# A change to a kernel

A Trainium2 kernel in raw Bass. Each change is traced through the code before it is run; then its result is given, and at the end why.

## The inputs

From the reference program:

~~~python
D_MODEL = 1024
BATCH = 1
SEQ = 256
DEPTH = 2
GRID_W = 64
CTX_LEN = 256
D_MIX = D_MODEL
HEAD_DIM = 64
CONV_CH = D_MIX // 4
CONV_K = 3
ATT_HEADS = D_MIX // 2 // HEAD_DIM
ATT_KV_HEADS = 2
ATT_GROUP = ATT_HEADS // ATT_KV_HEADS
WINDOW = 128
BLOCK = 128
GLA_HEADS = D_MIX // 4 // HEAD_DIM
GLA_DK = HEAD_DIM
GLA_DV = HEAD_DIM
GLA_RANK = 16
GLA_NORMALIZER = 16.0
GLA_CHUNK = 32
D_FF = ((8 * D_MODEL + 3 * 256 - 1) // (3 * 256)) * 256
N_MOD = 6
ROPE_BASE = 10000.0
EPS = 1e-6
COL_SIZES = (CONV_CH, CONV_CH, CONV_CH,
             ATT_HEADS * HEAD_DIM, ATT_KV_HEADS * HEAD_DIM, ATT_KV_HEADS * HEAD_DIM,
             GLA_HEADS * GLA_DK, GLA_HEADS * GLA_DK, GLA_HEADS * GLA_DV, GLA_HEADS * GLA_DV,
             2 * GLA_RANK)
N_IN = sum(COL_SIZES)
COL_SPLITS = tuple(int(v) for v in np.cumsum(COL_SIZES)[:-1])
N_MEM = 256
MLSTM_HEADS = 4
MLSTM_HEAD_DIM = D_MODEL // 16
MLSTM_WIDTH = MLSTM_HEADS * MLSTM_HEAD_DIM
MLSTM_CHUNK = 64
MLSTM_CONV = 4
def setup_inputs(seed=0):
    out = dict(first_inputs(seed))
    for name, value in second_inputs(seed + 1).items():
        if name != "x":
            out[name + "_2"] = value
    return out
def setup_inputs(seed=0):
    import zlib
    import numpy as np
    out = dict(_drawn_inputs(seed))
    spreads = {}
    factors = {'attn_sink': 3.886,
     'gla_norm_g': 3.989,
     'mlstm_b_i_2': 51.435,
     'conf_ln_b_2': 3.094,
     'norm_xattn_w_2': 3.54,
     'norm_final_w_2': 8.481,
     'mlstm_norm_w_2': 3.621}
    for name, (base, spread) in spreads.items():
        noise = np.random.default_rng([zlib.crc32(name.encode()), seed]).standard_normal(out[name].shape)
        drawn = base * np.exp(spread * noise) if base else spread * noise
        out[name] = __import__('jax').numpy.asarray(drawn.astype(out[name].dtype))
    for name, factor in factors.items():
        out[name] = (out[name] * factor).astype(out[name].dtype)
    return out
~~~

## The kernel

This version passes the check below. Parts that the changes do not touch are left out, as marked.

~~~python
from contextlib import ExitStack
import numpy as np
import concourse.bass as bass
from concourse import mybir
F32 = mybir.dt.float32
F32R = mybir.dt.float32r
U8 = mybir.dt.uint8
ALU = mybir.AluOpType
ACT = mybir.ActivationFunctionType
AX = mybir.AxisListType
P = 128
D = 1024
KT = D // P
T = 256
# ... lines 15 to 24 left out
AHEAD = 2
FFN_PIECES = FT + 2 * FT // 4
MOD_PIECES = 6 * D // 256
EARLY = 8
# ... lines 29 to 34 left out
    for layer in range(DEPTH):
# ... lines 36 to 38 left out
    for layer in range(DEPTH):
# ... lines 40 to 49 left out
for _name, _w in (("mean", P), ("pair", 2), ("ident", P), ("head_mean", P), ("tri", P), ("tri_r", P), ("ones", P),
# ... lines 51 to 55 left out
WINDOWS = (MOD_PIECES, 2 * MOD_PIECES - EARLY - MOD_PIECES)
# ... lines 57 to 60 left out
def stream_kinds():
    return (["mod"] * EARLY + ["split"] * FIRST_SPLITS[0] + ["mod"] * WINDOWS[0]
# ... lines 63 to 68 left out
def build(nc, A, y_out):
    with ExitStack() as ctx:
# ... lines 71 to 79 left out
        hT = sb("hT", [P, KT, 2 * T])
        h_lo = sb("h_lo", [P, KT, 2 * T], F32R, over="hT")
# ... lines 82 to 103 left out
        bank = [psum[:, i, :] for i in range(8)]
        Zt = Z[:, :].rearrange("p (f n) -> p f n", n=2 * T)
        hflat = hT[:, :, :].rearrange("p a b -> p (a b)")
        mixflat = mixT[:, :, :].rearrange("p a b -> p (a b)")
        def const(name, lo=0, hi=None):
            a, b = CONST[name]
            return cst[:, a + lo:(b if hi is None else a + hi)]
        def v(name, layer=0, lo=0, hi=None):
# ... lines 112 to 114 left out
        def sem(name):
            if name not in sems:
                sems[name] = ctx.enter_context(nc.semaphore(name))
            return sems[name]
        def await_next(e, name, n=1):
            k = seen[e.engine, name] = seen.get((e.engine, name), 0) + n
            e.wait_ge(sem(name), k)
        def base(e, name):
            return seen.get((e.engine, name), 0)
        def advance(e, name, n):
            seen[e.engine, name] = base(e, name) + n
# ... lines 126 to 150 left out
        def split_ahead(e, who, more=1, it=0, upto=None):
            wanted[who] = wanted.get(who, AHEAD) + more
            end = wanted[who] if upto is None else min(wanted[who], upto)
            for s in range(splits.get(who, 0), end):
                n = split_place(s)
                raw, hi, lo = ring[:, n % SLOTS, :], ring_hi[:, s % SPLITS, :], ring_lo[:, n % SLOTS, :]
                if who == "act":
                    e.wait_ge(sem(f"piece_in_{n % SLOTS}"), 16 * (n // SLOTS + 1) + it * (16 * LOOP // SLOTS))
                    if s >= SPLITS:
                        e.wait_ge(sem("piece_used"), split_place(s - SPLITS) + 1 + it * LOOP)
                    e.activation(hi, raw, ACT.Copy).then_inc(sem("piece_rounded"), 1)
                else:
                    e.wait_ge(sem("piece_rounded"), s + 1 + it * LOOP)
                    e.tensor_tensor(lo, raw, hi.bitcast(F32), ALU.subtract).then_inc(sem("piece_split"), 1)
            splits[who] = end
        def mm(pe, *args, last_of=None, **kw):
            ins = pe.matmul(*args, **kw)
            if last_of:
                ins.then_inc(sem(last_of), 1)
            elif stream["release"]:
                ins.then_inc(sem("piece_used"), 1)
                stream["release"] = False
            return ins
# ... lines 174 to 177 left out
        def pe_products(pe, groups, ready, who=None, late=None, at=range(4), inside=lambda k: None, before=lambda g: None):
# ... lines 179 to 181 left out
            def term(g, k):
# ... lines 183 to 185 left out
                for i, (w, a) in enumerate(((hi, 0), (hi, 1), (lo, 0))):
                    last = k == len(terms) - 1 and i == 2
                    mm(pe, bank[at[g % 4]][:, 0:n], stationary(w, a), moving(w, a), start=k == 0 and i == 0, stop=last,
                       last_of=f"product_in_{whose(g, who)}" if last else None)
                if k == len(terms) - 1 and (g + 1 == len(groups) or groups[g + 1][4] == "new"):
                    stream["release"] = True
            for g, group in enumerate(groups):
# ... lines 193 to 201 left out
                for k in range(len(group[0])):
                    if g == front - 1:
                        inside(k)
                        await_next(pe, ready)
                        for first in range(g):
                            term(first, k)
# ... lines 208 to 212 left out
        def take_products(e, me, groups, who=None, between=lambda g: None, upto=None, at=range(4)):
            for g, (_, rows_, n, evs, held) in enumerate(groups):
                if held == "new":
                    split_ahead(e, me, upto=upto)
                if whose(g, who) != me:
                    advance(e, f"product_out_{whose(g, who)}", 1)
# ... lines 219 to 238 left out
                        e.wait_ge(sem("product_out_act"), count)
# ... lines 240 to 257 left out
            return res
        def token_major(outs, first=0, lo=0, n=256, held="new"):
            res = []
            for i, out in enumerate(outs):
                t0 = (first + i) * P
                wide = 256 if lo == 0 else n
                terms = [((lambda _, p, k=k, t0=t0: h(p, k, t0, t0 + P)),
                          (lambda w, _, k=k: w[:, k * 256 + lo:k * 256 + lo + wide])) for k in range(KT)]
# ... lines 266 to 275 stand in the diff
                if k == tiles[0]:
                    await_next(pe, "squares_summed")
                else:
                    pe.wait_ge(sem("squared"), sq + k + 1)
                mm(pe, bank[b][:, n0:n1], const("mean"), hT[:, k, n0:n1], start=k == tiles[0], stop=k == tiles[-1],
                   last_of=last_of if k == tiles[-1] else None)
            advance(pe, "squared", KT)
        def act_square(act, k, n0, n1, gains=None):
            ins = act.activation(hT[:, k, n0:n1], xT[:, k, n0:n1], ACT.Square)
            if gains:
                ins = act.activation(hT[:, k, T:2 * T], xT[:, k, n0:n1], ACT.Square, scale=gains(k))
            ins.then_inc(sem("squared"), 1)
        def act_squares(act, n0, n1):
            for k in range(KT):
                act_square(act, k, n0, n1)
        def dve_sum_squares(dve, k, n0, n1, last):
            dve.wait_ge(sem("squared"), base(dve, "squared") + k + 1)
            ins = dve.tensor_tensor(hT[:, k, n0:n1], hT[:, k - 1, n0:n1], hT[:, k, n0:n1], ALU.add)
            if last:
                ins.then_inc(sem("squares_summed"), 1)
            else:
                link(dve, ins)
# ... lines 298 to 305 left out
        def dve_sum_residual(n):
            def step(dve, g):
                for k in {3: (1,), 5: (2, 3), 6: (4, 5)}.get(g, ()):
                    dve_sum_squares(dve, k, 0, n, k == 5)
                if g == KT - 1:
                    advance(dve, "squared", KT)
            return step
        def act_rms(act, b, n0, n1):
            await_next(act, "mean_square")
            rs = mixT[:, 0, n0:n1]
            link(act, act.activation(rs, bank[b][:, n0:n1], ACT.Ln, bias=EPS))
            act.activation(rs, rs, ACT.Exp, scale=-0.5).then_inc(sem("inverse_rms"), 1)
        def act_apply_tile(act, segments, k):
            await_next(act, "normed")
            for a, b, gain, shift, rs in segments:
                hi, z = a_hi[:, k, a:b], hT[:, k, a:b]
# ... lines 322 to 326 left out
        def dve_norm_tile(dve, segments, k):
            for a, b, gain, shift, rs in segments:
                ins = dve.scalar_tensor_tensor(hT[:, k, a:b], xT[:, k, a:b], gain(k), rs, ALU.mult, ALU.mult)
            ins.then_inc(sem("normed"), 1)
        def dve_rest_tile(dve, segments, k, ready):
            await_next(dve, "h_rounded")
            for a, b, gain, shift, rs in segments:
                hi, lo, z = a_hi[:, k, a:b].bitcast(F32), h_lo[:, k, a:b], hT[:, k, a:b]
                if shift is None:
                    ins = dve.tensor_tensor(lo, z, hi, ALU.subtract)
                else:
                    ins = dve.scalar_tensor_tensor(lo, z, shift(k), hi, ALU.add, ALU.subtract)
            ins.then_inc(sem(ready), 1)
# ... lines 340 to 350 stand in the diff
                if first <= g < first + KT:
                    act_apply_tile(act, [segment], g - first)
            return step
        def dve_later_half(dve, segment, first):
            def step(g):
                if first <= g < first + KT:
                    dve_norm_tile(dve, [segment], g - first)
                if first < g <= first + KT:
                    dve_rest_tile(dve, [segment], g - first - 1, "late_split")
            return step
        rs_last = hT[:, 0, T:2 * T]
        def pe_last_norm(pe, pre):
            for k in range(KT):
                if k % 2 == 0:
                    pe.wait_ge(sem("last_squared"), 4 * (pre == "o") + k // 2 + 1)
                mm(pe, bank[2][:, 0:T], const("mean"), hT[:, k, 0:T], start=k == 0, stop=k == KT - 1,
                   last_of="last_mean" if k == KT - 1 else None)
        def act_last_norm(act, pre):
            act.preload_act_table_set("natural_log")
            for b in range(4):
                act.wait_ge(sem(pre + "_x_added"), N_EXP * 4 + b + 1)
                act.activation(hT[:, 2 * b:2 * b + 2, 0:T], xT[:, 2 * b:2 * b + 2, 0:T], ACT.Square)\
# ... lines 373 to 376 left out
        def dve_last_norm(dve, pre):
            dve.wait_ge(sem("last_root"), 1 + (pre == "o"))
            for k in range(KT):
                ins = dve.scalar_tensor_tensor(hT[:, k, 0:T], xT[:, k, 0:T], v("final2", 0, k, k + 1), rs_last,
# ... lines 381 to 399 left out
        def pe_ffn(pe, run, off=0, ready="h_split", between=lambda f: None):
            def up(w, f, half, k):
                for i, (wp, ap) in enumerate(THREE):
                    last = k == KT - 1 and i == 2
                    mm(pe, ups(run)[2 * (f % 2) + half][:, 0:T], w[wp][:, k * 256 + half * P:k * 256 + (half + 1) * P],
                       h(ap, k, off, off + T), start=k == 0 and i == 0, stop=last,
                       last_of="up" if last and half else None)
# ... lines 407 to 421 left out
            for q in range(2 * FT):
# ... lines 423 to 427 left out
                for d in range(4):
                    for i, (wp, ap) in enumerate(THREE):
                        last = f == FT - 1 and i == 2
                        mm(pe, downs(run, half)[d][:, 0:T], w[wp][:, (q % 4) * 512 + d * P:(q % 4) * 512 + (d + 1) * P],
                           hid(f, ap), start=f == 0 and i == 0, stop=last, last_of="down" if last else None)
                if q % 4 == 3:
                    stream["release"] = True
        def act_ffn(act, run, off, gains=None, between=lambda f: None):
            act.preload_act_table_set("silu_and_others")
            for f in range(FT + 1):
                if f < FT:
                    split_ahead(act, "act")
# ... lines 440 to 449 left out
            for j in range(FT // 2):
                split_ahead(act, "act")
# ... lines 452 to 456 left out
        def dve_ffn(dve, run, off, gains, upto=4, n1=None, between=lambda f: None):
            n1 = off + T if n1 is None else n1
            for f in range(FT + 1):
                if f < FT:
                    split_ahead(dve, "dve")
# ... lines 462 to 469 left out
            for j in range(FT // 2):
                split_ahead(dve, "dve")
                if j == FT // 4 + 1:
                    for k in range(1, 4):
                        dve_sum_squares(dve, k, off, n1, k + 1 == upto)
# ... lines 475 to 481 left out
            for k in range(4, upto):
                dve_sum_squares(dve, k, off, n1, k + 1 == upto)
            advance(dve, "squared", KT)
        BUF, TURN, MIX = 3, 2, 3
        def s_buf(pair, i, e):
            b = 2 * (i % BUF) + e
            return hflat[:, b * 514:(b + 1) * 514] if pair["sinks"] else hT[:, b, 0:T]
# ... lines 489 to 495 left out
        def pe_attention(pe, pairs, between=lambda i: None):
# ... lines 497 to 499 left out
            for i in range(n + MIX):
                if i < n:
# ... lines 502 to 506 left out
                    for j in range(len(p["scores"][0])):
                        for e in range(2):
                            l, r, m = p["scores"][e][j]
                            last = j == len(p["scores"][0]) - 1
                            mm(pe, bank[(6 if p["apart"] else 0) + e][:, 0:m], l, r, start=j == 0, stop=last,
                               last_of=("decays_in" if p["apart"] else "scores") if last else None)
                    if i >= 1 and p["apart"]:
                        pe.wait_ge(sem("scores_read"), s_rd + 2 * i)
                    for e in range(2 if p["apart"] else 0):
                        l, r = p["apart"][e]
                        mm(pe, bank[e][:, 0:p["nk"]], l, r, start=True, stop=True, last_of="scores")
                if 0 <= i - TURN < n:
# ... lines 519 to 521 left out
                    for e in range(2):
                        pe.wait_ge(sem("probs"), p_rdy + 2 * j + e + 1)
                        for b in range(p["nk"] // P):
                            ins = pe.transpose(bank[2 + e][:, b * P:(b + 1) * P],
                                               s_buf(p, j, e)[:, b * P:(b + 1) * P], const("ident"))
                        ins.then_inc(sem("turned"), 1)
                if i >= MIX:
# ... lines 529 to 536 left out
                    for b, e in turns:
                        rows_, at = p["place"][e]
                        mm(pe, bank[4 + j % 2][rows_, at], p["v"][e][b], pt_buf(p, j, e)[:, b * P:(b + 1) * P],
                           start=b == 0, stop=b == nb - 1, last_of="mixed" if (b, e) == turns[-1] else None)
                between(i)
            advance(pe, "scores_read", 2 * n)
            advance(pe, "probs", 2 * n)
            advance(pe, "probs_turned", 2 * n)
            advance(pe, "heads_out", n)
            advance(pe, "neg_max", n)
        def act_attention(act, pairs, between=lambda i: None):
# ... lines 548 to 580 left out
            advance(act, "neg_max", n)
            advance(act, "turned", 2 * n)
            advance(act, "mixed", n)
            if pairs[0]["sinks"]:
                advance(act, "sink_put", 2 * n)
        def dve_attention(dve, pairs, between=lambda i: None):
# ... lines 587 to 629 left out
            advance(dve, "scores", 2 * n)
            advance(dve, "exps", 2 * n)
            advance(dve, "turned", 2 * n)
        def pool_sinks(pool, pairs, after):
# ... lines 634 to 642 left out
            advance(pool, "turned", 2 * len(pairs))
# ... lines 644 to 673 left out
        def pe_mod_piece(pe, m):
# ... lines 675 to 677 left out
            for k in range(KT):
                q = slice(k % 4 * 32, k % 4 * 32 + 32)
                mm(pe, bank[6 + m % 2][q, 0:256], c_mat[:, k, :], w[:, k * 256:(k + 1) * 256], start=k < 4, stop=k >= 4,
                   last_of="mod_sums" if k == KT - 1 else None)
            stream["release"] = True
        rows_m = mixflat[:, 3072:4096].rearrange("p (m n) -> p m n", m=4)
        def mod_row(m):
            for ms in (range(EARLY), *IN_HEADS):
# ... lines 686 to 688 left out
        def act_mod_rows(act, m):
            act.wait_ge(sem("mod_sums"), m + 1)
            act.activation(mod_row(m), bank[6 + m % 2][:, 0:256], ACT.Copy).then_inc(sem("mod_rows"), 1)
        def pe_mod_columns(pe, ms):
            pe.wait_ge(sem("mod_rows"), ms.stop)
            for m in ms:
                for j in range(2):
                    mm(pe, bank[7][:, 256 + 4 * m + 2 * j:258 + 4 * m + 2 * j], mod_row(m)[:, j * P:(j + 1) * P],
                       const("pair"), start=True, stop=True, last_of="mod_columns" if m == ms.stop - 1 and j == 1 else None)
        def dve_mod_take(dve, first, n):
            layer, p = divmod(first, MOD_PIECES)
            link(dve, dve.tensor_tensor(modT[:, layer, 2 * p:2 * (p + n), :],
                                        bank[7][:, 256 + 4 * first:256 + 4 * (first + n)].rearrange("p (j s) -> p j s", s=2),
# ... lines 702 to 711 left out
        IN_HEADS = (range(EARLY, EARLY + 12), range(MOD_PIECES + EARLY, MOD_PIECES + EARLY + 4))
        IN_LEVELS = (range(IN_HEADS[0].stop, MOD_PIECES + EARLY), range(IN_HEADS[1].stop, 2 * MOD_PIECES))
        def pe_first(pe):
# ... lines 715 to 720 left out
            for m in range(4, EARLY):
                pe_mod_piece(pe, m)
            pe_mod_columns(pe, range(EARLY))
        def act_first(act):
            act.wait_ge(sem("c_in"), 16)
            act.wait_ge(sem("c_cleared"), 1)
            act.activation(c_mat[:, :, 0:2], c_in[:, :].rearrange("p (k s) -> p k s", s=2), ACT.Silu)\
               .then_inc(sem("c_ready"), 1)
            act_mod_rows(act, 0)
# ... lines 730 to 744 stand in the diff
                if i < n:
                    pe_mod_piece(pe, IN_HEADS[layer][i])
            return step
        def act_mod_heads(act, layer):
            def step(i):
                if 0 < i <= len(IN_HEADS[layer]):
                    act_mod_rows(act, IN_HEADS[layer][i - 1])
# ... lines 752 to 754 left out
        def b1_segment(layer, which, s):
            return (s * T, (s + 1) * T, (lambda k: a1[:, layer, which, k, s:s + 1]),
                    (lambda k: modT[:, layer, 24 * which + k, s:s + 1]), mixT[:, 0, s * T:(s + 1) * T])
# ... lines 758 to 760 left out
        def pe_in_steps(pe, layer):
            def step(g):
                if g == GATES_IN:
                    pe_gla_gates(pe, layer)
                if g == TURNS:
                    pe.wait_ge(sem("neg_abs"), 2 * layer + 2)
                    for j in range(5):
                        mm(pe, bank[4 + j // 2][:, j % 2 * T:(j % 2 + 1) * T], const("rot"), Zt[:, 6 + j, 0:T],
                           start=True, stop=True, last_of="rotated")
                    for t in range(4):
                        ins = pe.transpose(bank[7][:, t * P:(t + 1) * P], Zt[:, 18, t * P:(t + 1) * P], const("ident"))
# ... lines 772 to 793 left out
                    dve.wait_ge(sem("product_out_act"), in_outs[layer] + 3)
# ... lines 795 to 802 left out
        def dve_rope(dve):
            await_next(dve, "rotated", 5)
            for j in range(5):
                z, t = Zt[:, 6 + j, 0:T], TURNED[:, j, :]
                dve.tensor_tensor(t, bank[4 + j // 2][:, j % 2 * T:(j % 2 + 1) * T], const("sin"), ALU.mult)\
                   .then_inc(sem("rotated_read"), 1)
                link(dve, dve.tensor_tensor(z, z, const("cos"), ALU.mult))
# ... lines 810 to 823 left out
        def b1_pairs(layer):
            pairs = []
            for s in range(2 if layer == 0 else 1):
                for t in range(4):
                    for q in range(TT):
# ... lines 829 to 831 left out
                        if s == 0:
                            mask = const("masks", 0, 512) if q == 1 else const("masks", 384, 896)
                        else:
                            mask = const("masks", 128, 384)
# ... lines 836 to 857 left out
        def pe_gla_gates(pe, layer):
            for t in range(4):
                for d in range(2):
                    ps = bank[4 + 2 * d + t // 2][:, (t % 2) * 256:(t % 2 + 1) * 256]
                    at = slice(32 * d, 32 * d + 17)
                    mm(pe, ps, lr_ones[at, t * P:(t + 1) * P], gate_w[at, layer, :], start=True, stop=True,
                       last_of="gates" if t % 2 else None)
        def pe_gla_decays(pe):
            for half in range(2):
                await_next(pe, "log_gates")
                for d in range(2):
                    for c in range(2):
                        for t in (2 * half, 2 * half + 1):
                            mm(pe, bank[4 + 2 * d + c][:, t * P:(t + 1) * P],
                               gG[:, t, d * 256 + c * P:d * 256 + (c + 1) * P],
                               const("tri" if d == 0 else "tri_r"), start=True, stop=True,
                               last_of="decays" if t == 3 else None)
# ... lines 875 to 910 left out
        def pe_gla_levels(pe, layer):
            tiles = range(4 if layer == 0 else 2)
            rd = base(pe, "gram_read")
            for t in tiles:
                if t == 3:
                    pe.wait_ge(sem("gram_read"), rd + 1)
                for h in range(4):
                    r = slice((h % 2) * HD, (h % 2 + 1) * HD)
                    mm(pe, gram(t, h), GK[r, h // 2, t * P:(t + 1) * P],
                       GQ[r, h // 2, t * P:(t + 1) * P], start=True, stop=True,
                       last_of="grams" if h == 3 else None)
            nt = len(tiles)
            pe_mod_columns(pe, IN_HEADS[layer])
            for l in range(LEVELS):
                await_next(pe, "level")
                for t in tiles:
# ... lines 927 to 930 left out
                    for h in range(4):
                        r = slice((h % 2) * HD, (h % 2 + 1) * HD)
                        at = slice(t * P, (t + 1) * P)
                        mm(pe, gram(t, h), keys_at[r, h // 2, at], queries_at[r, h // 2, at], start=True, stop=True,
                           last_of="grams" if h == 3 else None)
# ... lines 936 to 939 left out
            advance(pe, "gram_read", nt * (1 + LEVELS))
            pe.wait_ge(sem("gram_read"), base(pe, "gram_read"))
        HEAD_COLUMNS = (2, 2 + len(IN_LEVELS[0]) // 2 + 1)
        def act_gla_levels(act, layer):
            n = 2 * T if layer == 0 else T
            for l in range(LEVELS):
# ... lines 946 to 949 left out
                for m in in_level(layer, l - 1) if l else ():
                    act_mod_rows(act, m)
# ... lines 952 to 966 left out
        def dve_gla_levels(dve, layer):
# ... lines 968 to 990 left out
            for t in range(nt):
                dve.wait_ge(sem("grams"), gr + t + 1)
                eye = const("ident").unsqueeze(1).to_broadcast([P, 2, P])
# ... lines 994 to 1012 left out
            advance(dve, "grams", nt * (1 + LEVELS))
            advance(dve, "gram_read", nt * (1 + LEVELS))
# ... lines 1015 to 1018 left out
            first, end = batch(layer)
            await_next(dve, "mod_columns", len(IN_LEVELS[layer]) // 2 + 1)
            if layer == 0:
                dve_mod_take(dve, first, MOD_PIECES - first)
                first = MOD_PIECES
            dve_mod_take(dve, first, end - first)
# ... lines 1025 to 1028 left out
        def pe_gla_out(pe, layer):
            outs = (0, 1, 2, 3) if layer == 0 else (0, 1)
            def turn(b):
                await_next(pe, "keys_decayed")
                for j in (2 * b, 2 * b + 1):
                    d, t = STEPS[j]
                    for c in range(2):
                        ins = pe.transpose(kv(j)[:, c * P:(c + 1) * P], gK[:, d, c, KEY_TILES[d].index(t), :],
                                           const("ident"))
                ins.then_inc(sem("keys_turned"), 1)
            def within(ts):
                for t in ts:
                    for h in range(4):
                        mm(pe, gO[(h % 2) * HD:(h % 2 + 1) * HD, h // 2, t, :],
                           tok[:, t * 384 + P + h * HD:t * 384 + P + (h + 1) * HD], gA[:, t, h, :],
                           start=t % 2 == 0 and h < 2, stop=False, skip_group_check=True)
            def step(b):
                await_next(pe, "keys_copied")
                for j in (2 * b, 2 * b + 1):
                    t = STEPS[j][1]
                    for c in range(2):
                        mm(pe, kv(j)[:, c * P:(c + 1) * P], gKt[:, j, c * P:(c + 1) * P],
                           tok[:, t * 384 + P + c * P:t * 384 + P + (c + 1) * P], start=True, stop=True,
                           last_of="state_step" if j % 2 and c == 1 else None)
# ... lines 1053 to 1061 left out
            first = base(pe, "state_first")
            own = base(pe, "state")
            uses = [(i, d) for i in range(3) for d in range(2) if ORDER[d][i + 1] in outs]
            for i, d in uses:
                t = ORDER[d][i + 1]
                if i == 0:
                    pe.wait_ge(sem("state_first"), first + d + 1)
# ... lines 1069 to 1112 left out
        def pe_head_means(pe, layer):
            n = 2 * T if layer == 0 else T
            for c in range(2):
                await_next(pe, "gla_squared")
                mm(pe, bank[5 + c][:, 0:n], const("head_mean"), gSq[:, c, 0:n], start=True, stop=True,
                   last_of="gla_mean_square")
# ... lines 1119 to 1201 left out
        def pe_mixer(pe, layer):
            def step(g):
                if g == CONV:
                    w = whole_slot(pe)
                    pe.wait_ge(sem("shifted"), 256 * (layer + 1))
                    for c in range(2):
                        for m in range(8):
                            for q in range(4):
                                at = ((c * 4 + q) * 8 + m) * 32
                                mm(pe, bank[5][32 * q:32 * q + 32, c * T:(c + 1) * T], w[:, at:at + 32],
                                   CPS[:, c, q, 4 * m:4 * m + T], start=m == 0, stop=m == 7,
                                   last_of="conv_sums" if m == 7 and q == 3 else None)
# ... lines 1214 to 1219 left out
                if g == MEANS:
                    await_next(pe, "conv_out", 2)
                    for c in range(2):
                        mm(pe, bank[6][:, 0:T], const("mean"), z2(6 + c), start=c == 0, stop=c == 1,
                           last_of="ln_mean" if c == 1 else None)
                if g == VARS:
                    for c in range(2):
                        await_next(pe, "ln_squared")
                        mm(pe, bank[7][:, 0:T], const("mean"), z2(8 + c), start=c == 0, stop=c == 1,
                           last_of="ln_var" if c == 1 else None)
# ... lines 1230 to 1276 left out
                    dve.wait_ge(sem("product_out_act"), act_outs[layer] + 3 + c)
# ... lines 1278 to 1286 left out
                    dve.wait_ge(sem("product_out_act"), act_outs[layer] + 8)
# ... lines 1288 to 1484 left out
        def pe_router(pe):
            for t in range(2):
                for k in range(KT):
                    out = bank[4 + 2 * t + k // 4][:, (k % 4) * P:(k % 4 + 1) * P]
                    for part in range(2):
                        mm(pe, out, h(part, k, t * P, (t + 1) * P).bitcast(F32), const("ident"), start=part == 0,
                           stop=part == 1, last_of="h_turned" if part == 1 and k % 4 == 3 else None)
            await_next(pe, "choices")
            mm(pe, bank[0][:, 0:N_EXP], const("tri"), RK[:, 0, :], start=True, stop=True)
            for b, last in ((1, "tri"), (2, "ones")):
                mm(pe, bank[b][:, 0:N_EXP], const("ones"), RK[:, 0, :], start=True, stop=False)
                mm(pe, bank[b][:, 0:N_EXP], const(last), RK[:, 1, :], start=False, stop=True,
                   last_of="choice_counts" if b == 2 else None)
            phase_end(pe)
        PAIRS = FT // 2
        def pe_scatter(pe, pre, s, i, blocks):
            pe.wait_ge(sem(pre + "_y_copied"), s * 2 + 2)
            for b in blocks:
                if b >= 2:
                    pe.wait_ge(sem(pre + "_x_added"), s * 4 + b - 1)
                for c in range(2):
                    d = 2 * b + c
                    mm(pe, bank[6 + b % 2][:, c * T:(c + 1) * T], y_e[:, d * P:(d + 1) * P], place_w[1 - i],
                       start=True, stop=True, last_of=pre + "_scattered" if c == 1 else None)
# ... lines 1509 to 1514 left out
        def pe_gather(pe, pre, r, pair):
            pe.wait_ge(sem(pre + "_selected"), r + 1)
            for k in range(KT if pair else 0):
                for t in range(2):
                    mm(pe, g_sums[k // 4][:, k % 4 * T:(k % 4 + 1) * T], g_tok[t][:, k * P:(k + 1) * P],
                       select[:, t, :, :].rearrange("p u n -> p (u n)"), start=t == 0, stop=False)
                for t in range(2):
                    mm(pe, g_sums[k // 4][:, k % 4 * T:(k % 4 + 1) * T], g_tok[2 + t][:, k * P:(k + 1) * P],
                       select[:, t, :, :].rearrange("p u n -> p (u n)"), start=False, stop=t == 1,
                       last_of=pre + "_gathered" if k % 4 == 3 and t == 1 else None)
            for t in range(2):
                ins = pe.transpose(bank[3][:, t * P:(t + 1) * P], select_w[:, t, :], const("ident"))
# ... lines 1527 to 1535 left out
        def dve_select(dve, pre, following, pair):
            for t in range(2):
                pos = POS[:, t, following[0]]
                ins = dve.tensor_scalar(select_w[:, t, :], const("iota"), pos, GT[:, t, following[0]],
                                        ALU.is_equal, ALU.mult)
                for u in range(2 if pair else 0):
                    ins = dve.tensor_scalar(select[:, t, u, :], const("iota"), POS[:, t, following[u]], None,
# ... lines 1543 to 1550 left out
        def pe_expert(pe, pre, r, i, it, pair):
            def turn(j):
# ... lines 1553 to 1557 left out
                for c in range(2):
                    ins = pe.transpose(bank[2 + j % 2][:, c * P:(c + 1) * P], hid_tok[j % 2][:, c * P:(c + 1) * P],
                                       const("ident"))
                ins.then_inc(sem(pre + "_turned"), 1)
            pe.wait_ge(sem(pre + "_slots_split"), pair * 2 + 2)
            for j in range(PAIRS):
                if j >= 2:
                    pe.wait_ge(sem(pre + "_full"), r * PAIRS + j - 1)
                for k in range(KT):
                    if k % 4 == 0:
                        w = piece_slot(pe, it=it)
                    for m, (wp, ap) in enumerate(THREE):
                        last = k == KT - 1 and m == 2
                        mm(pe, bank[j % 2], g_part[ap][:, (2 * k + i) * P:(2 * k + i + 1) * P],
                           w[wp][:, k % 4 * 512:(k % 4 + 1) * 512], start=k == 0 and m == 0, stop=last,
                           last_of=pre + "_up" if last else None)
# ... lines 1574 to 1579 left out
            for q in range(2 * FT):
# ... lines 1581 to 1587 left out
                for m, (wp, ap) in enumerate(THREE):
                    last = f == FT - 1 and m == 2
                    mm(pe, bank[4 + half], hid_e(f, ap), w[wp][:, (q % 4) * 512:(q % 4 + 1) * 512],
                       start=f == 0 and m == 0, stop=last, last_of=pre + "_down" if last else None)
# ... lines 1592 to 1598 left out
        def act_expert(act, pre, r, i, it, pair):
            for j in range(PAIRS + 1):
                if j < PAIRS:
                    split_ahead(act, "act", 2, it=it)
# ... lines 1603 to 1608 left out
                else:
                    split_ahead(act, "act", it=it)
# ... lines 1611 to 1615 left out
            for j in range(PAIRS):
                if j:
                    split_ahead(act, "act", it=it)
# ... lines 1619 to 1624 left out
        def dve_expert(dve, pre, r, i, it, pair, following):
            for j in range(PAIRS + 1):
                if j < PAIRS:
                    split_ahead(dve, "dve", 2, it=it)
# ... lines 1629 to 1635 left out
                else:
                    split_ahead(dve, "dve", it=it)
# ... lines 1638 to 1644 left out
            for j in range(PAIRS):
                if j:
                    split_ahead(dve, "dve", it=it)
# ... lines 1648 to 1651 left out
        def pe_experts(pe, pre, first):
            n0, s0 = stream["n"], stream["s"]
            pe_gather(pe, pre, 0, True)
            release_now(pe)
            if first:
                with pe.Fori(0, N_EXP // 2, 1) as e:
                    for i in range(2):
                        pe_expert(pe, pre, e * 2 + i, i, e + first, e)
# ... lines 1660 to 1665 left out
            stream["n"], stream["s"] = n0, s0
        def act_experts(act, pre, first):
            n0, w0 = splits["act"], wanted["act"]
# ... lines 1669 to 1671 left out
            if first:
                with act.Fori(0, N_EXP // 2, 1) as e:
                    for i in range(2):
                        act_expert(act, pre, e * 2 + i, i, e + first, e)
# ... lines 1676 to 1678 left out
            splits["act"], wanted["act"] = n0, w0
        def dve_experts(dve, pre, first):
            n0, w0 = splits["dve"], wanted["dve"]
            dve_select(dve, pre, (slice(0, 1), slice(1, 2)), True)
            dve_gather(dve, pre, 0)
            if first:
                with dve.Fori(0, N_EXP // 2, 1) as e:
                    for i in range(2):
                        dve_expert(dve, pre, e * 2 + i, i, e + first, e,
# ... lines 1688 to 1692 left out
            splits["dve"], wanted["dve"] = n0, w0
# ... lines 1694 to 1719 left out
        def pe_mem_mean(pe, f):
            if f == MEM_ROOT - 1:
                pe.wait_ge(sem("mem_summed"), 1)
                mm(pe, bank[4][:, 0:T], const("mean"), hT[:, KT - 1, T:2 * T], start=True, stop=True, last_of="mem_mean")
        def act_mem_root(act, f):
            if f == MEM_SQUARES:
                act.wait_ge(sem("mem_in"), 16)
            if MEM_SQUARES <= f < MEM_SQUARES + KT:
                k = f - MEM_SQUARES
                act.activation(hT[:, k, T:2 * T], xT[:, k, T:2 * T], ACT.Square).then_inc(sem("mem_squared"), 1)
# ... lines 1730 to 1734 left out
        def dve_mem_norm(dve, f):
# ... lines 1736 to 1738 left out
            if 0 < k < KT:
                ins = dve.tensor_tensor(hT[:, k, T:2 * T], hT[:, k - 1, T:2 * T], hT[:, k, T:2 * T], ALU.add)
# ... lines 1741 to 1765 left out
        def _(sp):
# ... lines 1767 to 1770 left out
                sp.dma_start(ring[:, s, :], src).then_inc(sem(f"piece_in_{s}"), 16)
            for n in range(2 * SLOTS):
                if n == 2:
                    sp.dma_start(xT[:, :, 0:T], A["xT"]).then_inc(sem("x_in"), 16)
                    sp.dma_start(xT[:, :, T:2 * T], A["ctxT"]).then_inc(sem("x_in"), 16)
                if n == 4:
                    sp.dma_start(vec[:, :], A["vectors"]).then_inc(sem("vectors_in"), 16)
# ... lines 1778 to 1784 stand in the diff
            rounds = n_pieces // SLOTS
            with sp.Fori(2, rounds, 1) as r:
                for s in range(SLOTS):
                    sp.wait_ge(sem("piece_used"), (r - 1) * SLOTS + s + 1)
                    load(r * SLOTS + s, s)
            for s in range(n_pieces % SLOTS):
                sp.wait_ge(sem("piece_used"), (rounds - 1) * SLOTS + s + 1)
                load(rounds * SLOTS + s, s)
# ... lines 1793 to 1801 left out
            for half in range(2):
                sp.wait_ge(sem("y_ready"), half + 1)
                tiles = slice(4 * half, 4 * half + 4)
                sp.dma_start(y_out[:, tiles, :], hT[:, tiles, 0:T]).then_inc(sem("y_stored"), 16)
# ... lines 1806 to 1854 left out
                    phase_end(pe)
                    with pe.If(pe.value_load(overflow[0:1, 0:1], min_val=0, max_val=1) > 0):
                        pe_experts(pe, "o", N_EXP // 2)
                        pe_last_norm(pe, "o")
                    pe.nop()
        @block.scalar
        def _(act):
            for layer in range(DEPTH):
# ... lines 1863 to 1872 stand in the diff
                steps = act_in_steps(act, layer)
                take_products(act, "act", b1_groups(layer), B1_WHO, lambda g: (later(g), steps(g)), FIRST_SPLITS[layer])
                phase_end(act)
                act_attention(act, b1_pairs(layer), act_mod_heads(act, layer))
                phase_end(act)
                act_gla_levels(act, layer)
                act_gla_out(act, layer)
                act_gla_norm(act, layer)
# ... lines 1881 to 1883 left out
                act_rms(act, 5, 0, n)
                act_apply(act, [b1_segment(layer, 1, 0)])
                if layer == 0:
                    act_ffn(act, 0, 0, between=act_later_half(act, b1_segment(0, 1, 1), 3))
# ... lines 1888 to 1890 left out
            for layer in range(DEPTH):
# ... lines 1892 to 1894 left out
                else:
                    act_rms(act, 4, 0, T)
# ... lines 1897 to 1905 left out
                act_rms(act, 4, 0, T)
# ... lines 1907 to 1914 left out
                act_rms(act, 4, 0, T)
# ... lines 1916 to 1926 left out
                        act_experts(act, "o", N_EXP // 2)
                        act_last_norm(act, "o")
                    act.nop()
        @block.vector
        def _(dve):
            for layer in range(DEPTH):
                n = 2 * T if layer == 0 else T
                if layer == 0:
# ... lines 1935 to 1941 stand in the diff
                    dve.wait_ge(sem("rest_in"), 48)
                    link(dve, dve.tensor_copy(lvl_mask[:, :, :].rearrange("p l n -> p (l n)"), Z[:, 0:LEVELS * P]))
                dve.memset(lr_ones, 1.0).then_inc(sem("masks_taken"), 1)
                later = dve_later_half(dve, b1_segment(1, 0, 1), 0) if layer else lambda g: None
                steps = dve_in_steps(dve, layer)
                take_products(dve, "dve", b1_groups(layer), B1_WHO, lambda g: (later(g), steps(g)), FIRST_SPLITS[layer])
                phase_end(dve)
                dve_attention(dve, b1_pairs(layer))
# ... lines 1950 to 1957 left out
                dve_apply(dve, [b1_segment(layer, 1, 0)])
                if layer == 0:
                    dve_ffn(dve, 0, 0, lambda q: gate_gain(0, 1)(q, 0), KT,
                            between=dve_later_half(dve, b1_segment(0, 1, 1), 3))
                    dve_ffn(dve, 1, T, lambda q: gate_gain(0, 1)(q, 1))
                else:
                    dve_ffn(dve, 2, 0, lambda q: gate_gain(1, 1)(q, 0), n1=2 * T, between=lambda f: dve_mem_norm(dve, f))
            for layer in range(DEPTH):
                if layer == 0:
                    dve_two_norms(dve)
                    await_next(dve, "inverse_rms")
                    dve_apply(dve, [two_segment])
                    dve_first_normed(dve)
                else:
                    await_next(dve, "inverse_rms")
                    dve_apply(dve, [b2_segment("norm_mix", 1)])
# ... lines 1974 to 1981 left out
                dve_apply(dve, [b2_segment("norm_x", layer)])
# ... lines 1983 to 1990 left out
                dve_apply(dve, [b2_segment("norm_ffn", layer)])
# ... lines 1992 to 2019 left out
def constants():
# ... lines 2021 to 2023 left out
    c["mean"] = np.full((P, P), 1.0 / D)
# ... lines 2025 to 2039 left out
    after = np.where(r[None, :] >= r[:, None], 0.0, NEG)
# ... lines 2041 to 2081 left out
def kernel(**inputs):
# ... lines 2083 to 2088 left out
    for l in range(DEPTH):
# ... lines 2090 to 2095 left out
        if l == 0:
            pieces += [mods[0:EARLY], by_columns(w), mods[EARLY:EARLY + MOD_PIECES], by_columns(out)]
        else:
            pieces += [by_columns(w), mods[EARLY + MOD_PIECES:], by_columns(out)]
# ... lines 2100 to 2114 left out
    pieces.append(pieces[-2 * N_EXP][0:AHEAD])
# ... lines 2116 to 2159 left out
~~~

## The check

Each version is built for the chip and then run in the instruction-level simulator with its race detector on. The run must end, and the outputs must be finite and agree with the reference within bounds. A version can fail by a data race, a semaphore race, a deadlock, NaN or inf, wrong values, a read of memory that it has not written, or a refusal by the build. The simulator fills memory that was never written with NaN and refuses most reads of bytes that still belong to an earlier tile.

## Change 1, to the kernel above

~~~diff
--- before.py
+++ after.py
@@ -266,10 +266,9 @@
                 res.append((terms, P, wide, copy(out, n), held if i == 0 else "same"))
             return res
         def pe_norm(pe, n0, n1):
-            for k in range(KT):
-                await_next(pe, "squared")
-                mm(pe, bank[0][:, n0:n1], const("mean"), hT[:, k, n0:n1], start=k == 0, stop=k == KT - 1,
-                   last_of="mean_square" if k == KT - 1 else None)
+            await_next(pe, "squares_summed")
+            mm(pe, bank[0][:, n0:n1], const("mean"), hT[:, KT - 1, n0:n1], start=True, stop=True, last_of="mean_square")
+            advance(pe, "squared", KT)
         def pe_mean(pe, b, tiles, n0, n1, last_of="mean_square"):
             sq = base(pe, "squared")
             for k in tiles:
@@ -340,11 +339,13 @@
         def act_apply(act, segments):
             for k in range(KT):
                 act_apply_tile(act, segments, k)
-        def dve_apply(dve, segments):
+        def dve_apply(dve, segments, first=lambda: None):
             for k in range(KT):
                 dve_norm_tile(dve, segments, k)
                 if k:
                     dve_rest_tile(dve, segments, k - 1, "h_split")
+                else:
+                    first()
             dve_rest_tile(dve, segments, KT - 1, "h_split")
         def act_later_half(act, segment, first):
             def step(g):
@@ -730,15 +731,22 @@
             act_mod_rows(act, 1)
             act.wait_ge(sem("x_in"), 32)
             act_squares(act, 0, 2 * T)
-            for m in range(2, EARLY):
+            for m in range(2, 4):
                 act_mod_rows(act, m)
+            act_rms(act, 0, 0, 2 * T)
+            for m in range(4, EARLY):
+                act_mod_rows(act, m)
+            split_ahead(act, "act", 0)
         def dve_first(dve):
             dve.memset(c_mat[:, :, :], 0.0).then_inc(sem("c_cleared"), 1)
+            dve.wait_ge(sem("x_in"), 32)
+            for k in range(1, KT):
+                dve_sum_squares(dve, k, 0, 2 * T, k == KT - 1)
+            advance(dve, "squared", KT)
+            split_ahead(dve, "dve", -1)
             dve.wait_ge(sem("vectors_in"), 16)
             await_next(dve, "mod_columns")
             dve_mod_take(dve, 0, EARLY)
-            dve.wait_ge(sem("x_in"), 32)
-            advance(dve, "squared", KT)
         def pe_mod_heads(pe, layer):
             n = len(IN_HEADS[layer])
             def step(i):
@@ -1778,7 +1786,7 @@
                 if n >= SLOTS:
                     sp.wait_ge(sem("piece_used"), n - SLOTS + 1)
                 load(n, n % SLOTS)
-                if n == EARLY:
+                if n == EARLY + AHEAD:
                     sp.dma_start(cst[:, N_FIRST:N_CONST], A["constants"][:, N_FIRST:N_CONST]).then_inc(sem("rest_in"), 16)
                     sp.dma_start(Z[:, 0:LEVELS * P], A["level_masks"]).then_inc(sem("rest_in"), 16)
                     sp.dma_start(gate_w[:, :, :], A["gate_w"]).then_inc(sem("rest_in"), 16)
@@ -1863,10 +1871,9 @@
                 n = 2 * T if layer == 0 else T
                 if layer == 0:
                     act_first(act)
-                act_rms(act, 0, 0, 2 * T)
-                if layer == 0:
                     act_apply(act, [b1_segment(0, 0, 0), b1_segment(0, 0, 1)])
                 else:
+                    act_rms(act, 0, 0, 2 * T)
                     act_apply(act, [b1_segment(1, 0, 0)])
                 in_outs[layer] = base(act, "product_in_act")
                 later = act_later_half(act, b1_segment(1, 0, 1), 0) if layer else lambda g: None
@@ -1935,7 +1942,7 @@
                     dve_first(dve)
                 await_next(dve, "inverse_rms")
                 if layer == 0:
-                    dve_apply(dve, [b1_segment(0, 0, 0), b1_segment(0, 0, 1)])
+                    dve_apply(dve, [b1_segment(0, 0, 0), b1_segment(0, 0, 1)], lambda: split_ahead(dve, "dve", 1))
                 else:
                     dve_apply(dve, [b1_segment(1, 0, 0)])
                 if layer == 0:
~~~

### Trace

1. The hunks, in order.
 - `pe_norm`: eight matmuls over `hT[:, k]` become one over `hT[:, KT - 1]` into bank 0. The wait changes from `squared` to `squares_summed`, and `squared` is only advanced.
 - `dve_apply`: gains a `first` callback, called after norm tile 0.
 - `act_first`: mod rows 2..3, then `act_rms` (bank 0, `mixT[:, 0]`), then rows 4..7, then splits of ring pieces.
 - `dve_first`: `x_in` wait moved up, sums over `hT` in place, one split ahead.
 - SP: the `rest_in` loads move from n == 8 to n == 10.
 - ACT main: `act_rms` now called there for layer 1 only.
 - DVE main: layer 0 passes `split_ahead(dve, "dve", 1)` as `first`.

2. The sum. ACT runs `act_squares(act, 0, 2 * T)`: eight tiles, one `squared` each, 1..8. DVE, with base 0, runs k = 1..7. At k = 1 it waits for 2 and writes hT1 = hT0 + hT1. At k = 4 it waits for 5 and reads hT3, its own linked result. At k = 7 it waits for 8, writes hT7 and increments `squares_summed` to 1. Every step except the last goes through `link`, which separates a write from the next read on the same engine. Tile 7 then holds the whole sum, and one matmul with `mean` (1/D everywhere) gives the mean over 8 × 128 = 1024 channels. The value is right.

3. Are the counts right afterwards? PE records `squares_summed` 1 through `await_next` and `squared` 8 through `advance`; DVE advances `squared` by 8. Layer-0 FFN sums therefore start from the same base as before. The extra `squares_summed` is matched by one extra `await_next`. Callers of `pe_norm` are on left-out lines. A caller after the FFN would have added running sums in the old form, since `dve_ffn` accumulates tiles in place. The printed code gives `pe_mean` with its `squares_summed` wait for that case.

4. Does the new matmul lose a ring release? `mm` has `if last_of: ... elif stream["release"]:`. The old norm's k = 0 matmul carried no `last_of`, so it could emit `piece_used`. The new one carries `mean_square`, so a pending release stays set. It is paid by the next unlabelled matmul. In `pe_mod_piece(pe, 4)` the k = 0 matmul is unlabelled, and the flag is set again only at that piece's end. The count is not lost, only later. Could piece 4's own load need it? SP waits only for n >= SLOTS, and the old `n == EARLY` inside `range(2 * SLOTS)` requires SLOTS >= 5. Piece 4 is loaded without a wait, so no cycle arises.

5. Is n == 10 still inside `range(2 * SLOTS)`? If SLOTS were 5, the range would end at 9, the rest loads would vanish and DVE would hang at `rest_in` 48. SLOTS is left out. The expert loop takes 2 pieces for each of PAIRS = FT // 2 turns plus one for every four of 2·FT. D_FF = (8959 // 768)·256 = 2816, so FT is 22 and an expert uses 22 + 11 = 33 pieces. A Fori trip with two experts uses 66. The slot `n % SLOTS` and the wait step `16 * LOOP // SLOTS` need SLOTS to divide that trip. Divisors of 66 that are at least 5 begin at 6, so the range is at least 12 and n = 10 is reached. With 6 slots, loading piece 10 needs `piece_used` 5, reached by the first matmul of mod piece 5. That piece needs nothing from the rest loads. `rest_in` still totals 3 × 16 = 48.

6. PE and ACT order. `act_rms` now stands between rows 3 and 4 and waits for `mean_square`. Would PE reach `pe_norm` without rows 4..7? The lines before `for m in range(4, EARLY)` are left out; the break at 4 in that loop fits the norm after piece 3. In that order pieces 0..3 produce `mod_sums` 4, ACT drains rows 2 and 3, the norm waits for DVE's sum, and ACT continues with the root. Pieces 6 and 7 need rows 4 and 5, which follow the root. No cycle. If the norm stood after `pe_mod_columns`, which waits for `mod_rows` 8, there would be a deadlock; no printed line puts it there. This remains the main uncertainty.

7. Does `rs = mixT[:, 0, 0:2T]` collide with mod rows? The root is mixflat columns 0..511; `rows_m` is 3072..4095, but `mod_row`'s body is left out. With the norm before the columns, the old ACT also wrote the root after `mean_square`, unordered against PE's column reads of rows 0..7. An overlap would have been a race in the version that passes, so rows 0..7 are disjoint from the root. Writing rows 4..7 after it harms nothing.

8. Splits. ACT: `wanted` = 2 + 0 = 2, s = 0 and 1, pieces 8 and 9; then take_products asks for 3, as formerly. DVE: 2 − 1 = 1, so s = 0; the callback gives 2, so s = 1; then 3. Pieces are neither skipped nor repeated. Each DVE subtraction waits for `piece_rounded` s + 1 before writing `lo`, and ACT waits for `piece_in`. The overlays of `ring_hi` are left out; ACT writes it only after `mod_sums` 8, when the early products are complete.

9. Does DVE's split 0 block the chain? It waits for ACT's split, after rows 4..7 and the root. These need only the sum DVE has already signalled, PE's pieces, and loads 8 and 9. With 6 slots, loads 8 and 9 need `piece_used` 3 and 4, the latter paid at piece 4's first matmul. PE's columns need `mod_rows` 8, not DVE. DVE then takes `mod_columns`. In the callback, split 1 was rounded by ACT before `act_apply` began, so ACT waiting for `normed` cannot hold it. Closed.

10. Overwrites. `dve_norm_tile` writes hT0..7 after `inverse_rms`. That follows the root, which follows the norm matmul's read of hT7; hT0..6 were read only by DVE, in links but for the last step, whose `squares_summed` the norm matmul waits for. Bank 0 is next used by products, which come after the h_split chain starting from `inverse_rms`. `x_in` 32 is still waited for before DVE reads `xT`, and `vectors_in` before the gains. Layer 1 keeps its own `act_rms`, so `inverse_rms` has one increment per wait in both layers.

11. Weighing. The riskiest new access is PE's single read of hT7. It is closed by `ins.then_inc(sem("squares_summed"), 1)` at k = 7 and PE's `await_next`. The remaining risks, where `pe_norm` stands and what `ring_hi` overlays, lie on left-out lines; the printed split at piece 4 favours the order that runs. The forecast is a pass.

Verdict before the run: it passes the check (chance of passing: 86 in 100).

### Result

The version failed with a data race.

~~~text
RaceCondition: Single-core race (core 0)
WRITE(Z_55) without proper synchronization with prior op READ(Z_55) which is DVE instruction #45, but this WRITE is only synchronized with DVE instructions through #44.
Prior Instruction I-24000 : DVE TensorCopy wait:S[rest_in]>=48 out=[dt.uint8@lvl_mask_63_set:[[896, 128], [1, 896]]] in=[dt.float32@Z_55_set:[[11264, 128], [1, 896]]]  update:S[own_DVE]++1
Current Instruction I-19297 : ACT Activation wait:S[product_in_act]>=1 out=[dt.float32@Z_55_set:[[11264, 128], [1, 512]]] in=[dt.float32@psum_set:[[4096, 128], [1, 512]], 0, 1, 0] func=ActivationFunctionType.Copy  update:S[product_out_act]++1
~~~

## Trying a fix

ACT Activation I-19297, released by `product_in_act` 1, writes a product into Z columns 0..511. DVE TensorCopy I-24000, behind `rest_in` 48, reads Z columns 0..895 for `lvl_mask`. ACT is ordered only through DVE #44; the copy is #45. Before the change, `take_products` made DVE's first `piece_split` after this copy, so PE's first product, and with it ACT's write, followed the copy. Now `split_ahead(dve, "dve", -1)` and the callback's `split_ahead(dve, "dve", 1)` deliver splits 0 and 1 before it. A repair must order the copy before ACT's first evacuation. The `lr_ones` memset follows the linked copy and raises `masks_taken`; an ACT wait for 1 before layer 0's `take_products` supplies the edge and keeps both early splits. DVE's own evacuations already follow the copy.

~~~diff
--- before.py
+++ after.py
@@ -1877,4 +1877,6 @@
                     act_apply(act, [b1_segment(1, 0, 0)])
                 in_outs[layer] = base(act, "product_in_act")
+                if layer == 0:
+                    act.wait_ge(sem("masks_taken"), 1)
                 later = act_later_half(act, b1_segment(1, 0, 1), 0) if layer else lambda g: None
                 steps = act_in_steps(act, layer)
~~~

The memset's increment follows the linked copy, so every ACT product write now follows the read of Z. No cycle appears: DVE's remaining work before it needs ACT's finished `h_rounded` increments and `rest_in`, whose loads need only early mod pieces. The absolute wait changes no recorded count, and layer 1's increment comes after it. Remaining risks are another increment of `masks_taken` on left-out lines, or another access that leaned on the old first split. A pass is likely. Chance of passing: 85 in 100.

The patched version passed the check.

The run confirms the missing edge and its closing; it was not run on a chip. The wait cures the fault. It gives up some overlap: ACT's split 2 and first evacuation now wait for the mask copy and memset. The copy could instead stand ahead of DVE's split 0, holding that split for `rest_in`; this was not run. That PE's first product waits for `piece_split`, and that `link` makes the memset wait for the copy, rests on left-out lines.

## Why change 1 failed

The deciding rule is that engines run independently and only semaphores order them, as the Trainium skill's architecture page states. Until the change, the place of DVE's first split in program order, behind the mask copy, protected `Z`. On a chip values could be wrong: if `rest_in` came late, products could replace mask bytes, or the loads replace products. How often is not run.

The trace in hindsight. Step 8 missed the fault. Its sentence "Pieces are neither skipped nor repeated" holds, but it checked only counts, the splits' own waits and the overlay of `ring_hi`, without asking what the old place of DVE's splits had ordered. Step 5 looked at `rest_in` only for whether its loads are issued and total 48, and step 10, on overwrites, visited hT, bank 0 and `xT` but never `Z`. Step 11 was wrong in turn: it forecast a pass, called PE's read of hT7 the riskiest new access and listed the remaining risks as the place of `pe_norm` and the overlay of `ring_hi`; `Z` is not among them.

The printed code had the parts: `Zt` is a view of `Z` that holds the in-projection outputs, the main DVE block puts the copy after `dve_apply` and before `take_products`, and ACT's printed path to `take_products` had no `masks_taken` wait.

Step 7 also closed partly on the passing version, which is weak support, though the runs do not contradict it.

To carry over. When a change hoists an instruction whose semaphore feeds another engine, list the reads and writes that it now passes on its own queue, and check whether another engine's conflicting access to those buffers was ordered after them only through that semaphore.
